# A change to a kernel

A Trainium2 kernel in Tile. Each change is traced through the code before it is run; then its result is given, and at the end why.

## The inputs

From the reference program:

~~~python
D_MODEL = 1024
BATCH = 1
SEQ = 512
DEPTH = 2
GRID_W = 64
CTX_LEN = 256
HEAD_DIM = 64
ROPE_BASE = 10000.0
NEG_INF = -1e30
EPS = 1e-6
POOL_WINDOWS = (2, 4, 8, 16)
POOL_GROUPS = 4
POOL_GROUP_DIM = 64
POOL_W = POOL_GROUPS * POOL_GROUP_DIM
NA_HEADS = 4
NA_ROWS = 8
NA_COLS = 16
NA_W = NA_HEADS * HEAD_DIM
SWA_HEADS = 4
SWA_KV_HEADS = 2
SWA_WINDOW = 128
SWA_BLOCK = 128
MLA_HEADS = 4
MLA_Q_RANK = 256
MLA_KV_RANK = 128
MLA_NOPE = 64
MLA_ROPE = 32
MLA_V = 64
MLA_Q_BLOCK = 128
MLA_SCALE = (MLA_NOPE + MLA_ROPE) ** -0.5
N_BRANCH = 4
BRANCH_W = 256
FFN_HIDDEN = -(-8 * D_MODEL // (3 * 256)) * 256
OFF_NA_K = 0
OFF_NA_V = OFF_NA_K + NA_W
OFF_SWA_K = OFF_NA_V + NA_W
OFF_SWA_V = OFF_SWA_K + SWA_KV_HEADS * HEAD_DIM
OFF_MLA_CKV = OFF_SWA_V + SWA_KV_HEADS * HEAD_DIM
OFF_MLA_KR = OFF_MLA_CKV + MLA_KV_RANK
KV_COLS = OFF_MLA_KR + MLA_ROPE
OFF_NA_Q = KV_COLS
OFF_SWA_Q = OFF_NA_Q + NA_W
OFF_MLA_CQ = OFF_SWA_Q + SWA_HEADS * HEAD_DIM
F32 = jnp.float32
def setup_inputs(seed: int = 0) -> dict:
    key = jax.random.key(seed)
    ks = jax.random.split(key, 24)
    D = D_MODEL
    L = DEPTH
    def nrm(k, shape, s):
        return jax.random.normal(k, shape, F32) * s
    return {
        "x": nrm(ks[0], (BATCH, SEQ, D), 1.0),
        "c": nrm(ks[1], (BATCH, D), 1.0),
        "ctx": nrm(ks[2], (BATCH, CTX_LEN, D), 1.0),
        "c_ctx": nrm(ks[3], (D,), 1.0),
        "ada_w": nrm(ks[4], (L, D, 6 * D), D ** -0.5),
        "ada_b": nrm(ks[5], (L, 6 * D), 0.01),
        "norm1_g": 1.0 + nrm(ks[6], (L, D), 0.1),
        "norm2_g": 1.0 + nrm(ks[7], (L, D), 0.1),
        "w_in": nrm(ks[8], (L, D, IN_COLS), D ** -0.5),
        "pool_w": nrm(ks[9], (L, POOL_GROUPS, POOL_GROUP_DIM, POOL_GROUP_DIM), POOL_GROUP_DIM ** -0.5),
        "pool_scale": 1.0 + nrm(ks[10], (L, POOL_W), 0.1),
        "na_rpb": nrm(ks[11], (L, NA_HEADS, 2 * NA_ROWS - 1, 2 * NA_COLS - 1), 0.1),
        "swa_sink": nrm(ks[12], (L, SWA_HEADS), 0.5),
        "mla_q_norm": 1.0 + nrm(ks[13], (L, MLA_Q_RANK), 0.1),
        "mla_kv_norm": 1.0 + nrm(ks[14], (L, MLA_KV_RANK), 0.1),
        "mla_w_uq": nrm(ks[15], (L, MLA_Q_RANK, MLA_HEADS * (MLA_NOPE + MLA_ROPE)), MLA_Q_RANK ** -0.5),
        "mla_w_uk": nrm(ks[16], (L, MLA_KV_RANK, MLA_HEADS, MLA_NOPE), MLA_KV_RANK ** -0.5),
        "mla_w_uv": nrm(ks[17], (L, MLA_KV_RANK, MLA_HEADS, MLA_V), MLA_KV_RANK ** -0.5),
        "w_branch": nrm(ks[18], (L, N_BRANCH, BRANCH_W, D), BRANCH_W ** -0.5),
        "w_out": nrm(ks[19], (L, D, D), D ** -0.5),
        "ffn_w1": nrm(ks[20], (L, D, FFN_HIDDEN), D ** -0.5),
        "ffn_w3": nrm(ks[21], (L, D, FFN_HIDDEN), D ** -0.5),
        "ffn_w2": nrm(ks[22], (L, FFN_HIDDEN, D), FFN_HIDDEN ** -0.5),
        "final_norm_g": 1.0 + nrm(ks[23], (D,), 0.1),
    }
def setup_inputs(seed=0):
    import zlib
    import numpy as np
    out = dict(_drawn_inputs(seed))
    spreads = {}
    factors = {'ada_b': 2.736, 'na_rpb': 8.0, 'swa_sink': 8.0, 'mla_q_norm': 8.0, 'mla_kv_norm': 3.281}
    for name, (base, spread) in spreads.items():
        noise = np.random.default_rng([zlib.crc32(name.encode()), seed]).standard_normal(out[name].shape)
        drawn = base * np.exp(spread * noise) if base else spread * noise
        out[name] = jnp.asarray(drawn.astype(out[name].dtype))
    for name, factor in factors.items():
        out[name] = (out[name] * factor).astype(out[name].dtype)
    return out
~~~

## The kernel

This version passes the check below. Parts that the changes do not touch are left out, as marked.

~~~python
from collections import deque
from contextlib import ExitStack, nullcontext
import numpy as np
import concourse.bass as bass
import concourse.tile as tile
from concourse import mybir
from concourse.masks import make_identity
from concourse._compat import with_exitstack
F32 = mybir.dt.float32
F32R = mybir.dt.float32r
I32 = mybir.dt.int32
AF = mybir.ActivationFunctionType
# ... lines 13 to 16 left out
D = 1024
NX = 512
NC_ = 256
NT = NX + NC_
KD = D // 128
# ... lines 22 to 32 left out
class Stream:
    def __init__(self):
        self.jobs, self.gen, self.job, self.late = deque(), None, None, []
    def add(self, run, load=None):
# ... lines 37 to 42 left out
    def defer(self, us, fn, key=None):
        self.late.append([us, fn, key])
    def need(self, *keys):
        while any(e[2] in keys for e in self.late):
            e = next(e for e in self.late if e[2] in keys)
            self.late.remove(e)
            e[1]()
    def flush(self):
        while self.late:
            self.late.pop(0)[1]()
    def step(self):
        if self.gen is None:
# ... lines 55 to 62 left out
        if us is None:
            self.job["done"], self.gen = True, None
            return 0.0
        for e in list(self.late):
            e[0] -= us
            if e[0] <= 0 and e in self.late:
                self.late.remove(e)
                e[1]()
        return us
    def until(self, job, late=True):
        while not job["done"]:
            self.step()
        if late:
            self.flush()
    def drain(self):
        while self.step() is not None:
            pass
        self.flush()
    def drive(self, gen):
        credit = 0.0
        for want in gen:
            credit += want
            while credit > 0:
                us = self.step()
                if us is None:
                    break
                credit -= us
@with_exitstack
def kernel_body(ctx: ExitStack, tc: tile.TileContext, a: dict, out: bass.AP):
    nc = tc.nc
    cp = ctx.enter_context(tc.tile_pool(name="cp", bufs=1))
    hp = ctx.enter_context(tc.tile_pool(name="hp", bufs=1))
    xp = ctx.enter_context(tc.tile_pool(name="xp", bufs=1))
    wp = ctx.enter_context(tc.tile_pool(name="wp", bufs=1))
    rp = ctx.enter_context(tc.tile_pool(name="rp", bufs=1))
    tp = ctx.enter_context(tc.tile_pool(name="tp", bufs=1))
    pp = ctx.enter_context(tc.tile_pool(name="pp", bufs=1, space=PSUM))
# ... lines 100 to 103 left out
        return rp.tile(shape, dtype, tag=tag, name=name, bufs=RBUFS[tag])
    def tmp(shape, dtype, name):
        return tp.tile(shape, dtype, tag="t", name=name, bufs=7)
    def psum(tag, name, n=512):
        return pp.tile([128, 512], F32, tag=tag, name=name, bufs={"mm": 3, "sc": 2, "tr": 2, "pv": 1}[tag])[:, :n]
    def act_copy(o, i, scale=1.0):
        nc.scalar.activation(out=o, in_=i, func=AF.Copy, scale=scale)
    def sub_hi(o, i, hi):
        nc.vector.tensor_tensor(out=o, in0=i, in1=hi.bitcast(F32), op=ALU.subtract)
    def mm3(ps, ah, al, bh, bl, start, stop):
        nc.tensor.matmul(ps, ah, bh, start=start, stop=False)
        nc.tensor.matmul(ps, ah, bl, start=False, stop=False)
        return nc.tensor.matmul(ps, al, bh, start=False, stop=stop).ins
    def split_w(raw, shape, name, tiles=None):
        hi, lo = tiles or (wp.tile(shape, F32R, tag="w" + t, name=name + t, bufs=4) for t in ("hi", "lo"))
        act_copy(hi, raw)
        cur["lo"].tensor_tensor(out=lo, in0=raw, in1=hi.bitcast(F32), op=ALU.subtract)
        return hi, lo
    def load_w(src, shape, name, tiles=None):
        raw = wp.tile(shape, F32, tag="wraw", name=name + "r", bufs=3)
        nc.sync.dma_start(raw, src)
        return split_w(raw, shape, name, tiles)
    def slab(w, c0, name, r0=0, kn=KD, keep=None):
        out = []
        for k in range(0, kn, 4):
            n = min(4, kn - k)
            src = w[r0 + 128 * k:r0 + 128 * (k + n), c0:c0 + 128].rearrange("(k p) c -> p k c", p=128)
            tiles = [big(keep, [128, n, 128], F32R, name + t) for t in ("hi", "lo")] if keep else None
            out.append((*load_w(src, [128, n, 128], name, tiles), k, n))
        return out
    def block(src, shape, name):
        tiles = [wp.tile(shape, F32R, tag="wb" + t, name=name + t, bufs=2) for t in ("hi", "lo")]
        return load_w(src, shape, name, tiles)
    st = Stream()
    cur = {"ada": None, "side": 0.0, "credit": 0.0, "groups": 0, "after": None, "lo": nc.gpsimd, "wants": (1.3, 2.0, 1.3, 1.4)}
    def mm_piece(ps, w, h, piece, step=4):
        kn = w[-1][2] + w[-1][3]
        s0, s1 = piece
        for hi, lo, k0, n in w:
            for j in range(n):
                hh, hl = h[k0 + j]
                cur["pe"] = mm3(ps, hi[:, j, :], lo[:, j, :], hh[:, s0:s1], hl[:, s0:s1], k0 + j == 0, k0 + j == kn - 1)
                if (j + 1) % step and j < n - 1:
                    continue
                cur["credit"] += cur["side"]
                while cur["credit"] >= 1:
                    cur["credit"] -= 1
                    ada_run(1)
                yield min(n, step) * 3 * (s1 - s0) / 2400
    def together(ps, ws, piece):
        for us in zip(*(mm_piece(p, w, cur["h"], piece, 1) for p, w in zip(ps, ws))):
            yield sum(us)
    def feat_job(w, c0, name, pieces, post):
        def run(ws):
            for p in pieces:
                ps = psum("mm", "ps_" + name, p[1] - p[0])
                yield from mm_piece(ps, ws, cur["h"], p)
                post(ps, p)
        return st.add(run, lambda: slab(w, c0, name))
    ident = cp.tile([128, 128], F32, name="ident")
    make_identity(nc, ident)
    ones = cp.tile([128, 128], F32, name="ones")
    nc.vector.memset(ones, 1.0)
    quads = cp.tile([128, 128], F32, name="quads")
    nc.vector.tensor_reduce(out=quads[:, 0:32], in_=ident.rearrange("p (q i) -> p i q", q=4), axis=AX.X, op=ALU.add)
    for q in range(1, 4):
        nc.vector.tensor_copy(quads[:, 32 * q:32 * q + 32], quads[:, 0:32])
    swm = cp.tile([128, 384], F32, name="swm")
    pedge = cp.tile([128, 2, 17], F32, name="pedge")
    sinkb = cp.tile([128, 2, 4], F32, name="sinkb")
    cols = cp.tile([128, 128], F32, name="cols")
    cols2 = cp.tile([128, 10], F32, name="cols2")
    mods = [cp.tile([128, 48, 2], F32, name=f"mod{l}") for l in range(2)]
    csp = cp.tile([128, KD, 4], F32R, name="csp")
    cs32 = cp.tile([128, KD, 2], F32, name="cs32")
    def c_ada(l, b):
        return cols[:, 48 * l + b:48 * l + b + 4]
    def c_norm(which, l, m):
        c0 = 96 + 16 * which + 8 * l + m
        return cols[:, c0:c0 + 4]
    def c_pool(l, i):
        return cols2[:, 2 * l + i:2 * l + i + 1]
# ... lines 186 to 190 left out
    def load_c():
        cr = tmp([8, 2, 128], F32, "cr")
# ... lines 193 to 195 left out
    def load_rows(parts):
        rows = tmp([128, 128], F32, "rows")
        n = 0
        for src in parts:
# ... lines 200 to 202 left out
    def turn_rows(rows, n, dst):
        ps = psum("sc", "ps_rows", n)
        nc.tensor.transpose(ps, rows[:n, :], ident[:n, :n])
        nc.vector.tensor_copy(dst, ps)
    def silu_c(cr):
        ct = tmp([8, 2, 128], F32, "ct")
# ... lines 209 to 211 left out
        ps = psum("sc", "ps_c", 16)
        for j in range(2):
            nc.tensor.transpose(ps[:, 8 * j:8 * j + 8], ct[:, j, :], ident[:8, :8])
        src = ps.rearrange("p (j k) -> p k j", j=2)
        nc.vector.tensor_copy(cs32, src)
        act_copy(csp[:, :, 0:2], src)
        sub_hi(csp[:, :, 2:4], src, csp[:, :, 0:2])
    def ada_cols(l, b0, src, nj):
# ... lines 220 to 228 left out
        kind, m = divmod(b0, KD)
        if kind in (1, 4):
            nc.vector.scalar_tensor_tensor(out=v, in0=v, scalar=1.0, in1=wide(c_norm(kind // 4, l, m)), op0=ALU.add, op1=ALU.mult)
        elif kind in (2, 5):
# ... lines 233 to 236 left out
    def ada_start():
        groups = (0, 8, 4, 12)
        steps = [(b0, k) for b0 in groups for k in range(KD)]
        w = {}
        def prepare(i):
# ... lines 242 to 247 left out
            w[i] = [rp.tile([128, 512], F32R, tag=t, name="ada" + t, bufs=3) for t in ("ph", "pl")]
            if i % 4 == 3:
                nc.vector.tensor_copy(w[i][0], raw)
            else:
                act_copy(w[i][0], raw)
            nc.vector.tensor_tensor(out=w[i][1], in0=raw, in1=w[i][0].bitcast(F32), op=ALU.subtract)
# ... lines 254 to 256 left out
        for i, (b0, k) in enumerate(steps):
            prepare(i + 4)
            if k == 0:
                ps = psum("tr", "ps_ada")
            wi = w.pop(i)
            n = 2 if i < 16 else 4
            if n == 2:
                nc.tensor.matmul(ps[0:2, :], cs32[:, k, :], wi, start=(k == 0), stop=(k == KD - 1))
            else:
                nc.tensor.matmul(ps[0:4, :], csp[:, k, :], wi[0], start=(k == 0), stop=False)
                nc.tensor.matmul(ps[0:4, :], csp[:, k, :], wi[1], start=False, stop=(k == KD - 1))
            yield
            if k == KD - 1:
                row = tmp([n, 512], F32, "adar")
                act_copy(row, ps[0:n, :])
                yield
                ps2 = psum("tr", "ps_adat", 4 * n)
# ... lines 274 to 283 left out
    def ada_rest():
        groups = [(0, b) for b in range(16, 48, 4)] + [(1, b) for b in range(0, 48, 4)]
        raws, loaded = {}, 0
        def load(n):
            nonlocal loaded
            while loaded < min(n, KD * len(groups)):
                (l, b0), k = groups[loaded // KD], loaded % KD
# ... lines 291 to 293 left out
        def finish(l, b0, nj, part):
            ps = psum("pv", "ps_ada", 32)
# ... lines 296 to 298 left out
            cur["groups"] += 1
        load(3)
        yield
        for i in range(KD * len(groups)):
            (l, b0), k = groups[i // KD], i % KD
# ... lines 304 to 306 left out
            if k == 0:
                acc = [psum("sc", "adaacc") for _ in range(nj)]
            if k == 2:
                ada_flush()
            with tc.issue_after(cur["after"]) if cur["after"] else nullcontext():
                for j in range(nj):
                    c = cs32[:, k, j:j + 1]
                    if k == 0:
                        nc.vector.tensor_scalar(out=acc[j], in0=raw, scalar1=c, scalar2=None, op0=ALU.mult)
                    else:
                        nc.vector.scalar_tensor_tensor(out=acc[j], in0=raw, scalar=c, in1=acc[j], op0=ALU.mult, op1=ALU.add)
            yield
            if k == KD - 1:
                part = cp.tile([128, 2, 16], F32, tag="adapart", name="adapart", bufs=1)
                for j in range(nj):
                    t = tmp([128, 512], F32, "adat")
                    nc.vector.transpose(t, acc[j])
                    nc.vector.tensor_reduce(out=part[:, j, :], in_=t.rearrange("p (c i) -> p c i", i=32), axis=AX.X, op=ALU.add)
                    if j == nj - 1:
                        cur["ada"] = lambda l=l, b0=b0, nj=nj, part=part: finish(l, b0, nj, part)
                    yield
        ada_flush()
    def ada_flush():
        if cur["ada"]:
            cur.pop("ada")()
            cur["ada"] = None
    def ada_all():
        yield from ada_start()
        yield from ada_rest()
    ada = ada_all()
    def ada_until(n):
        while cur["groups"] + (cur["ada"] is not None) < n:
            next(ada)
        ada_flush()
    def ada_run(n):
# ... lines 342 to 353 stand in the diff
            V.scalar_tensor_tensor(out=y, in0=t, scalar=1.5, in1=y, op0=ALU.add, op1=ALU.mult)
        return y
    def newton_col(v):
        hv, y, t = (cp.tile([128, 1], F32, tag=f"nc{c}", name=f"nc{c}", bufs=2) for c in "vyt")
        V = nc.vector
        V.tensor_scalar(out=t.bitcast(I32), in0=v.bitcast(I32), scalar1=1, scalar2=None, op0=ALU.logical_shift_right)
        V.tensor_scalar(out=y.bitcast(I32), in0=t.bitcast(I32), scalar1=-1, scalar2=0x5F3759DF, op0=ALU.mult, op1=ALU.add)
        V.tensor_scalar(out=hv, in0=v, scalar1=-0.5, scalar2=None, op0=ALU.mult)
        for _ in range(3):
            V.tensor_scalar(out=t, in0=y, scalar1=y, scalar2=hv, op0=ALU.mult, op1=ALU.mult)
            V.tensor_scalar(out=y, in0=t, scalar1=1.5, scalar2=y, op0=ALU.add, op1=ALU.mult)
        return y
    def square_add(acc, src, first):
        if first:
            nc.scalar.activation(out=acc, in_=src, func=AF.Square)
        else:
            sq = tmp([128, src.shape[1]], F32, "nsq")
            nc.scalar.activation(out=sq, in_=src, func=AF.Square)
# ... lines 372 to 381 stand in the diff
        cur["last"] = i.ins
        return dg
    def rstd_rows(dg, n, tag="sc"):
        ps = psum(tag, "ps_rstd", n)
        nc.tensor.matmul(ps, ones, dg, start=True, stop=True)
        return ps
    class Norm:
        def __init__(self, l, which, n):
            self.b = (0, 8) if which == 1 else (24, 32)
            self.l = l
            self.acc = big("c", [128, n], F32, "acc")
            self.dg = {}
        def squares(self, m, piece):
            s0, s1 = piece
            square_add(self.acc[:, s0:s1], cur["x"][m][:, s0:s1], m == 0)
        def stats(self, piece):
            s0, s1 = piece
            self.dg[piece] = rstd_diag(self.acc[:, s0:s1], s1 - s0, 1.0 / D)
        def apply(self, piece):
            s0, s1 = piece
            n, cond = s1 - s0, 0 if s0 < NX else 1
# ... lines 403 to 418 stand in the diff
    def new_x(name, n):
        return [xp.tile([128, n], F32, name=f"{name}{k}", tag=f"x{k}") for k in range(KD)]
    def x_half(t, j):
        rows = a["x"][0, 128 * t:128 * t + 128] if t < 4 else a["ctx"][0, 128 * (t - 4):128 * (t - 3)]
        return rows[:, 512 * j:512 * j + 512]
    def transposed(tiles, k, piece, name):
        s0, s1 = piece
        ps = psum("mm", name, s1 - s0)
        for t in range(s0 // 128, s1 // 128):
            nc.tensor.transpose(ps[:, 128 * t - s0:128 * t - s0 + 128], tiles[t][:, 128 * k:128 * k + 128], ident)
        return ps
    tm0 = []
    def load_tm(raw, l, k):
        for o, c0, n in ((0, O_NA_V, 256), (256, O_SWA_V, 128), (384, O_KR, 32)):
            nc.sync.dma_start(raw[:, o:o + n], a["w_in"][l][128 * k:128 * k + 128, c0:c0 + n])
    cur["h"] = new_h(0, 4)
    cr = load_c()
    rows = load_rows([rows_of(a[n]) for n in ("ada_b", "norm1_g", "norm2_g")])
    xt = []
    for t in range(6):
        xt.append([big("y" if t < 4 else "c", [128, 512], F32, "xt") for _ in range(2)])
        for j in range(2):
            nc.sync.dma_start(xt[t][j], x_half(t, j))
    for g in range(2):
        if g == 1:
            for k in range(3):
                raw = wp.tile([128, 416], F32, tag="wraw", name="tmr", bufs=3)
                load_tm(raw, 0, k)
                tm0.append(raw)
        for j in range(2):
            for k in range(KD):
# ... lines 450 to 459 left out
    for t0 in (0, 2, 4):
        for t in (t0, t0 + 1):
            for j in range(2):
                sq = tmp([128, 512], F32, "sq")
# ... lines 464 to 471 left out
        r = newton(ssum[:, c], 2, 1.0 / D)
# ... lines 473 to 476 left out
    def turn_xn(k, c):
        s0, s1 = (PL, PC)[c]
        ps = transposed([t[k // 4] for t in xt], k % 4, (s0, s1), "ps_xt")
        if c == 0:
            act_copy(xn[k][:, s0:s1], ps)
        else:
            nc.vector.tensor_copy(xn[k][:, s0:s1], ps)
    def start_h(k):
        for c, (s0, s1) in enumerate((PL, PC)):
            t = tmp([128, s1 - s0], F32, "nh")
            nc.vector.tensor_scalar(out=t, in0=xn[k][:, s0:s1], scalar1=mods[0][:, 8 + k, c:c + 1],
                                    scalar2=mods[0][:, k, c:c + 1], op0=ALU.mult, op1=ALU.add)
            hi, lo = (t_[:, s0:s1] for t_ in cur["h"][k])
            act_copy(hi, t)
            nc.gpsimd.tensor_tensor(out=lo, in0=t, in1=hi.bitcast(F32), op=ALU.subtract)
    ada_run(1)
    for k in range(KD):
        turn_xn(k, 0)
    ada_run(10)
    for k in range(KD):
        turn_xn(k, 1)
        ada_run(1)
    ada_run(2)
# ... lines 500 to 505 left out
    for l in range(2):
        last = l == 1
        w_in = a["w_in"][l]
        pieces = (PL,) if last else (PL, PC)
        split = ((0, 256), (256, 512)) if last else (PL, PC)
        TQ = NX if last else NT
        vst = dp.tile([NT, 384], F32, name=f"vst{l}")
        merged = [None] * KD
        mh = [None] * KD
        def pair(tag, n, name):
            return [big(tag, [128, n], F32R, name + t) for t in "hl"]
        kr = cp.tile([128, 6, 32], F32, name="kr", tag="kr")
        def tm_jobs():
# ... lines 519 to 526 left out
            def run(k, w):
                if k == 0:
                    ps.extend(psum(("mm", "mm", "mm", "sc", "sc", "tr" if last else "pv")[t], "ps_tm", 416) for t in range(6))
                hh, hl = cur["h"][k]
                for t in range(6):
                    c = slice(128 * t, 128 * t + 128)
                    mm3(ps[t], hh[:, c], hl[:, c], w[0], w[1], k == 0, k == KD - 1)
                yield 18 * 416 / 2400
                if k == KD - 1:
                    for t in range(6):
                        v = tmp([128, 416], F32, "tmv")
                        act_copy(v, ps[t])
                        nc.vector.tensor_copy(kr[:, t, :], v[:, 384:416])
                        nc.scalar.dma_start(vst[128 * t:128 * t + 128, :], v[:, 0:384])
            return [st.add(lambda w, k=k: run(k, w), lambda k=k: load(k)) for k in range(KD)]
        def load_v(src_fn, wait, key):
            raw = big("c", [128, 6, 2, 64], F32, "vraw")
            vs = []
            def halves():
                for e in range(2):
                    v = big("v", [128, 6, 128], F32R, "v")
                    act_copy(v[:, :, 0:64], raw[:, :, e, :])
# ... lines 549 to 566 left out
        def pool_job(i, ys):
            y, w_ = [], []
            def weights():
                if not w_:
                    if i == 1:
                        st.need("pool0")
                    wr = tmp([128, 128], F32, "pwr")
# ... lines 574 to 576 left out
                    w_.extend(cp.tile([128, 128], F32R, tag="pw" + t, name="pw" + t) for t in "hl")
                    act_copy(w_[0], wr)
                    sub_hi(w_[1], wr, w_[0])
                return w_
            def post(ps, piece):
# ... lines 582 to 589 left out
                act_copy(b0[:, 8:n + 8], ps)
                prev, lo, hi, both = b0, 1, n + 16, (1, 3)[i]
                for j in range((2, 4)[i]):
# ... lines 593 to 596 left out
                    else:
                        q = 1 << (j - 1)
                        lo, hi = lo + q, hi - q
                        x0, x1 = prev[rows, lo - q:hi - q], prev[rows, lo + q:hi + q]
                    nc.vector.tensor_tensor(out=dst[rows, lo:hi], in0=x0, in1=x1, op=ALU.add)
                    if j >= both:
                        act_copy(dst[0:64, 8:n + 8], prev[0:64, 8:n + 8])
# ... lines 604 to 606 left out
                nc.vector.scalar_tensor_tensor(out=m, in0=prev[:, 8:n + 8], scalar=pedge[:, i, 16:17], in1=u, op0=ALU.mult, op1=ALU.subtract)
                for e, c0 in ((0, 0), (8, n - 8)):
                    c = slice(c0, c0 + 8)
                    nc.vector.tensor_tensor(out=m[:, c], in0=prev[:, c0 + 8:c0 + 16], in1=pedge[:, i, e:e + 8], op=ALU.mult)
                    nc.vector.tensor_tensor(out=m[:, c], in0=m[:, c], in1=u[:, c], op=ALU.subtract)
                mhi, mlo = y[0][:, s0:s1], y[1][:, s0:s1]
                def halves():
                    w = weights()
                    act_copy(mhi, m)
                    sub_hi(mlo, m, mhi)
                    st.defer(2.0, lambda: project_(w), f"pool{i}")
                def project_(w):
                    ps2 = psum("pv", "ps_pw", n)
                    with tc.issue_after(cur["pe"]):
                        mm3(ps2, w[0], w[1], mhi, mlo, True, True)
                    sc = c_pool(l, i)
                    nc.scalar.activation(out=mhi, in_=ps2, func=AF.Copy, scale=sc)
                    nc.vector.scalar_tensor_tensor(out=mlo, in0=ps2, scalar=sc, in1=mhi.bitcast(F32), op0=ALU.mult, op1=ALU.subtract)
                st.defer(20.0, halves, f"pool{i}")
            return O_POOL + 128 * i, post
        def pool_jobs(ys):
            jobs = [pool_job(i, ys) for i in range(2)]
            if not last:
                return [feat_job(w_in, c0, "pool", pieces, post) for c0, post in jobs]
            def run(ws):
                ps = [psum("mm", "ps_pool") for _ in jobs]
# ... lines 633 to 636 left out
        def gate_job(i, y, m, before=None):
# ... lines 638 to 640 left out
            def run(w):
# ... lines 642 to 649 left out
                for s0, s1 in pieces:
                    n = s1 - s0
                    pg = psum("mm", "ps_gate", n)
                    yield from mm_piece(pg, w[0], cur["h"], (s0, s1))
                    py = psum("tr" if i == 3 else "mm", "ps_y", n)
                    for k in range(2):
                        mm3(py, w[1][0][:, k, :], w[1][1][:, k, :], y[k][0][:, s0:s1], y[k][1][:, s0:s1], k == 0, k == 1)
                    t = tmp([128, n], F32, "gt")
# ... lines 658 to 664 left out
                    if i == 3:
                        act_copy(mh[m][0][:, s0:s1], mg)
# ... lines 667 to 681 left out
        W_T0, W_T1, W_TR, W_PV = cur["wants"]
        def attend(heads):
            def turn(ps, ch, res):
# ... lines 685 to 690 left out
                for g0 in range(0, len(jobs), 4):
                    grp = jobs[g0:g0 + 4]
                    n = 128 * len(grp)
                    tr = psum("tr", "tr", n)
                    for j, (qi, c0) in enumerate(grp):
                        nc.tensor.transpose(tr[:, 128 * j:128 * j + 128], ps[qi][0][:, c0:c0 + 128], ident)
                    ph, pl = (rp.tile([128, 512], F32R, tag=t, name=t, bufs=3)[:, :n] for t in ("ph", "pl"))
                    act_copy(ph, tr)
                    sub_hi(pl, tr, ph)
# ... lines 700 to 702 left out
            def product(ch, where, probs, out):
                acc = psum("pv", "pv", 256)
# ... lines 705 to 728 left out
        def two_heads(y, head_of, view):
            box = []
            def out(e, acc):
# ... lines 732 to 735 left out
                act_copy(yf[r], acc[o])
                nc.vector.tensor_tensor(out=yf[r], in0=acc[r], in1=yf[r], op=ALU.add)
                if e == 1:
                    dst, i = view(y[0], yf)
                    act_copy(dst, i)
# ... lines 741 to 751 left out
        def ctx_att(score, v, e, sink=None, scale=1.0):
            def tile_p(i):
                s = psum("sc", "sc", 256)
# ... lines 755 to 757 left out
                if sink is not None:
# ... lines 759 to 762 left out
                nc.scalar.activation(out=p[:, :256], in_=s, func=AF.Exp, bias=nm, scale=scale, accum_out=sm)
                if sink is not None:
                    ex = stat("ex")
                    nc.scalar.activation(out=ex, in_=sink, func=AF.Exp, bias=nm)
# ... lines 767 to 771 left out
        def split_k(ps, piece, kd, kl, grid):
            s0, s1 = piece
            for e in range(2):
# ... lines 775 to 779 left out
                act_copy(dst[0], src)
                sub_hi(dst[1], src, dst[0])
                act_copy(kd[e][o, s0:s1], kd[e][r, s0:s1].bitcast(F32))
                nc.vector.tensor_copy(kl[e][o, s0:s1], kl[e][r, s0:s1].bitcast(F32))
        def split_q(ps, piece, q, grid):
            s0, s1 = piece
            for e in range(2):
# ... lines 787 to 792 left out
                act_copy(h_, src, 0.125)
                nc.vector.scalar_tensor_tensor(out=l_, in0=src, scalar=0.125, in1=h_.bitcast(F32), op0=ALU.mult, op1=ALU.subtract)
# ... lines 795 to 813 left out
        def na_bias(hd, nam):
            raw = tmp([128, 8, PADW], F32, "braw")
# ... lines 816 to 819 left out
            bt = big("c", [128, 3, 32, 8], F32, "bias")
# ... lines 821 to 824 left out
            st.defer(6.0, add, f"bias{hd // 2}")
            return bt
        def na_heads(pr, k, q, v, bias, y):
            kd, kl = k[0:2], k[2:4]
            def tile_p(e, b):
                st.need(f"bias{pr}")
                k0, nk, vv = NA_BLK[b]
                n = nk + NC_
                s = psum("sc", "sc")
# ... lines 834 to 837 left out
                nc.vector.tensor_tensor_reduce(out=p[:, :nk], in0=s[:, :nk], in1=bias[e][:, vv].rearrange("p j r -> p (j r)")[:, :nk],
# ... lines 839 to 843 left out
                nc.scalar.activation(out=p[:, nk:n], in_=s[:, nk:n], func=AF.Exp, bias=nm, accum_out=s2)
                nc.scalar.activation(out=p[:, :nk], in_=p[:, :nk], func=AF.Exp, bias=nm, accum_out=s1)
# ... lines 846 to 862 left out
            if not last:
                heads += two_heads(y, lambda e: ctx_att(lambda ps, i: qk(ps, q[e], NX + 128 * i, kd[e], kl[e], NX, NC_), v, e), nat_view(NX))
            return heads
        def rope_job(c0, name, pieces_, tab, post):
            def rotate(ps, piece):
# ... lines 868 to 870 left out
                f, t = tmp([128, 512], F32, "rf"), tmp([128, 512], F32, "rt")
                for r in range(0, 128, 32):
                    act_copy(t[r:r + 32], ps[r ^ 32:(r ^ 32) + 32])
# ... lines 874 to 894 left out
        def swa_heads(g, kd, kl, q, v, y):
            def tile_p(e, b):
# ... lines 897 to 900 left out
                sl, sx = psum("sc", "sc", nk), psum("sc", "sc", NC_)
# ... lines 902 to 912 left out
                nc.scalar.activation(out=p[:, nk:n], in_=sx, func=AF.Exp, bias=nm, accum_out=s2)
                nc.scalar.activation(out=p[:, :nk], in_=p[:, :nk], func=AF.Exp, bias=nm, accum_out=s1)
                nc.scalar.activation(out=ex, in_=sink, func=AF.Exp, bias=nm)
# ... lines 916 to 927 left out
            if not last:
# ... lines 929 to 931 left out
        def slab_uq(pr):
# ... lines 933 to 935 left out
            wh, wl = (wp.tile([128, 2, 2, 128], F32R, name="wq" + t, tag="w" + t, bufs=4) for t in ("hi", "lo"))
            for o0, i0, n in ((0, 0, 96), (96, 80, 16), (112, 64, 16)):
                for k in range(2):
                    act_copy(wh[:, k, :, o0:o0 + n], raw[:, k, :, i0:i0 + n])
                    sub_hi(wl[:, k, :, o0:o0 + n], raw[:, k, :, i0:i0 + n], wh[:, k, :, o0:o0 + n])
            return wh, wl
        def rope_keys():
            krt = tmp([128, 2, 4, 16], F32, "krt")
            nc.sync.dma_start(krt, a["k_kr"])
            t1, t2 = (tmp([128, 4, 16], F32, "krx") for _ in range(2))
# ... lines 946 to 950 left out
            nc.vector.tensor_tensor(out=x1, in0=x1, in1=t2, op=ALU.subtract)
            nc.vector.tensor_tensor(out=x2, in0=x2, in1=cs, op=ALU.mult)
            nc.vector.tensor_tensor(out=x2, in0=x2, in1=t1, op=ALU.add)
        def rope_rows_job(kt):
            def run(_):
                kt.extend([new_k(2), new_k(2)])
                for s0, s1 in (PL, PC):
                    ps = psum("sc", "ps_kr", s1 - s0)
                    for i in range(s0 // 128, s1 // 128):
                        nc.tensor.transpose(ps[0:32, 128 * i - s0:128 * i - s0 + 128], kr[:, i, :], ident)
                    act_copy(kt[0][0][64:96, s0:s1], ps[0:32])
# ... lines 962 to 966 left out
        def rms_jobs(c0, dst, pieces_, name):
            box, acc_ = [], {}
            def keep(i, ps, piece):
# ... lines 970 to 973 left out
                hi, lo = (t[:, s0:s1] for t in box[i])
                act_copy(hi, ps)
                sub_hi(lo, ps, hi)
                if i == 0:
                    acc_[piece] = tmp([128, n], F32, "nacc")
# ... lines 979 to 982 left out
                def stats():
                    dg = rstd_diag(acc, n, 1.0 / (128 * len(box)))
                    def rest():
                        rstd = rstd_rows(dg, n)
                        for j, b in enumerate(box):
                            hi, lo = (t[:, s0:s1] for t in b)
                            f = tmp([128, n], F32, "cf")
                            nc.vector.tensor_tensor(out=f, in0=hi.bitcast(F32), in1=lo.bitcast(F32), op=ALU.add)
                            nc.vector.scalar_tensor_tensor(out=f, in0=f, scalar=c_rms(l, len(box), j), in1=rstd, op0=ALU.mult, op1=ALU.mult)
                            act_copy(hi, f)
                            sub_hi(lo, f, hi)
# ... lines 994 to 997 left out
        def mla_q_job(pr, tab, cq):
            qs = []
            def run(wq):
                for e in range(2):
                    q = new_q()
                    qs.append(q)
                    for s0, s1 in pieces:
                        n = s1 - s0
                        ps = psum("tr", "ps_uq", n)
# ... lines 1007 to 1009 left out
                        if s0 == 0:
                            f, t = tmp([128, 512], F32, "qf"), tmp([128, 512], F32, "qt")
# ... lines 1012 to 1015 left out
                        act_copy(q[0][0:96, s0:s1], src)
# ... lines 1017 to 1019 left out
        def mla_k_job(pr, ck, kt):
            def run(wk):
                for s0, s1 in (PL, PC):
                    ps = psum("mm", "ps_uk", s1 - s0)
                    mm3(ps, wk[0], wk[1], ck[0][:, s0:s1], ck[1][:, s0:s1], True, True)
                    for e in range(2):
                        r = slice(64 * e, 64 * e + 64)
                        act_copy(kt[e][0][0:64, s0:s1], ps[r])
# ... lines 1028 to 1030 left out
        def mla_v_job(ck, vs):
            def run(wv):
                vs.extend(big("v", [128, 6, 128], F32R, "v") for _ in range(4))
                for t0 in range(0, 6, 2):
                    ps = psum("sc", "ps_uv").rearrange("p (t c) -> p t c", t=2)
# ... lines 1036 to 1038 left out
                    for e in range(4):
                        act_copy(vs[e][:, t0:t0 + 2, 0:64], ps[:, :, 64 * e:64 * e + 64])
# ... lines 1041 to 1044 left out
        def mla_heads(qs, kt, v, y):
# ... lines 1046 to 1048 left out
            def tile_p(e, b):
                sl, sx = psum("sc", "sc"), psum("sc", "sc", NC_)
# ... lines 1051 to 1059 left out
                nc.scalar.activation(out=p[:, :NX], in_=sl, func=AF.Exp, bias=nm, scale=MLA_SCALE, accum_out=s1)
                nc.scalar.activation(out=p[:, NX:NT], in_=sx, func=AF.Exp, bias=nm, scale=MLA_SCALE, accum_out=s2)
# ... lines 1062 to 1070 left out
            if not last:
                heads += two_heads(y, lambda e: ctx_att(lambda ps, i: qk3(ps, e, NX + 128 * i, NX, NC_), v, e, None, MLA_SCALE), nat_view(NX))
            return heads
        def mix():
# ... lines 1075 to 1077 left out
            bias, v = [], []
            def after_tm():
                v.extend((na_v(0, 4.0), na_v(1, 20.0)))
                rope_keys()
                cur["lo"] = nc.gpsimd
            if not last:
                cur["lo"] = nc.vector
                tm = tm_jobs()
                for k in range(4):
                    ada_run((10, 10, 0, 0)[k])
                    st.until(tm[k], False)
                for k in range(4, KD):
# ... lines 1090 to 1108 left out
            bias = [na_bias(e, nam) for e in range(2)]
            st.until(jk, False)
            v0, v1 = v
            st.defer(24.0, lambda: bias.extend(na_bias(2 + e, nam) for e in range(2)), "bias")
# ... lines 1113 to 1115 left out
            st.drive(attend(na_heads(0, k0, q0, v0, bias[0:2], y_na[0])))
# ... lines 1117 to 1123 left out
            st.need("bias")
            _, qs0 = swa_q_job(0, tab)
            jc, ck = rms_jobs(O_CKV, lambda: [pair("c", NT, "ck")], (PL, PC), "ckv")
            for m in range(5, KD):
                g = gate_job(0, y_pool, m)
            st.drive(attend(na_heads(1, k1, q1, v1, bias[2:4], y_na[1])))
# ... lines 1130 to 1155 left out
            for m in range(5, KD):
# ... lines 1157 to 1168 left out
        def turn_x(m):
# ... lines 1170 to 1173 left out
            if last:
                nc.sync.dma_start(x, xst[m])
                return
            for s0, s1 in (PL, PC):
                ps = psum("mm", "ps_xt", s1 - s0)
# ... lines 1179 to 1181 left out
                act_copy(x[:, s0:s1], ps)
        def before(m):
            if m == 1 and not last:
                cur["side"] = 1.4
            if m:
                turn_x(m - 1)
            if not last and m % 2 == 1 and m < 7:
                load_x(m // 2 + 1)
        def side_on(_):
            if not last:
                load_x(0)
            return
            yield
        st.add(side_on)
        for m in range(KD):
            gate_job(3, y_mla, m, before)
        def side_one(_):
            turn_x(KD - 1)
            if not last:
                ada_until(2)
            return
            yield
        st.add(side_one)
        def project_jobs(w, name, h_, b, new_norm, first, rest, r0=0, kn=KD):
            kept = {}
            nm = {}
            def add_x(ps, m, p):
                s0, s1 = p
                c = 0 if s0 < NX else 1
                x = cur["x"][m][:, s0:s1]
                nc.vector.scalar_tensor_tensor(out=x, in0=ps, scalar=mods[l][:, b + m, c:c + 1], in1=x, op0=ALU.mult, op1=ALU.add)
                if new_norm:
                    if not nm:
                        nm[0] = new_norm()
                    st.defer(1.5, lambda: nm[0].squares(m, p), p)
            def go(m, w_, ps_):
                for p in ps_:
                    ps = psum("tr" if b == 16 and p != first else "mm", "ps_" + name, p[1] - p[0])
                    yield from mm_piece(ps, w_, h_, p)
                    add_x(ps, m, p)
            def run(m, w_):
# ... lines 1223 to 1230 stand in the diff
                    st.defer(2.0, stats)
                    st.defer(5.5, apply, "norm")
            def stats():
                st.need(first)
                nm[0].stats(first)
            def apply():
                cur["h"] = new_h()
                nm[0].apply(first)
            def tail(m):
                yield from go(m, kept[m], rest)
                if m == KD - 1:
                    st.need("norm")
            for m in range(KD):
                keep = "y" if new_norm and rest and m in (4, 5) else None
                j = st.add(lambda w_, m=m: run(m, w_), lambda m=m, keep=keep: slab(w, 128 * m, name, r0, kn, keep))
            if new_norm and rest:
                for m in range(4, KD):
                    j = st.add(lambda _, m=m: tail(m))
            return j, nm
        _, nm2 = project_jobs(a["w_out"][l], "wo", mh, 16, lambda: Norm(l, 2, TQ), split[0], split[1:])
        def swiglu(g, p1, p3, p):
            s0, s1 = p
            t = tmp([128, s1 - s0], F32, "ft")
            nc.scalar.activation(out=t, in_=p1, func=AF.Tanh, scale=0.5)
            nc.vector.scalar_tensor_tensor(out=t, in0=t, scalar=1.0, in1=p1, op0=ALU.add, op1=ALU.mult)
            nc.vector.tensor_tensor(out=t, in0=t, in1=p3, op=ALU.mult)
            act_copy(g[0][:, s0:s1], t)
            sub_hi(g[1][:, s0:s1], t, g[0][:, s0:s1])
        def first_ffn_jobs(g):
            held = {}
            def first(w):
                held[0] = w
                g.append(pair("q", TQ, "g"))
                ps = [psum("mm", "ps_w13", split[0][1] - split[0][0]) for _ in range(2)]
                st.defer(1.0, stats, "stats")
                yield from together(ps, w, split[0])
                st.need("stats")
                nm2[0].apply(split[1])
                swiglu(g[0], *ps, split[0])
            def stats():
                st.need(split[1])
                nm2[0].stats(split[1])
            def one(i, q, w=None):
                if w:
                    held[1 + i] = w
                if i == 0 and q == 0:
                    g.append(pair("q", TQ, "g"))
                held["ps", i] = psum("mm", "ps_w13", split[q][1] - split[q][0])
                yield from mm_piece(held["ps", i], held[1 + i], cur["h"], split[q])
                if i:
                    swiglu(g[1], held["ps", 0], held["ps", 1], split[q])
                    if q == 0:
                        cur["side"] = 0.0 if last else 0.75
                        cur["after"] = cur["last"]
            def second(_):
                ps = [psum("mm", "ps_w13", split[1][1] - split[1][0]) for _ in range(2)]
                yield from together(ps, held[0], split[1])
                swiglu(g[0], *ps, split[1])
            st.add(first, lambda: [slab(a[n][l], 0, "w13", keep="y") for n in ("ffn_w1", "ffn_w3")])
            for i, n in enumerate(("ffn_w1", "ffn_w3")):
                st.add(lambda w, i=i: one(i, 0, w), lambda n=n: slab(a[n][l], 128, "w13"))
            for i in range(2):
                st.add(lambda _, i=i: one(i, 1))
            st.add(second)
        def ffn_jobs(c0, g, j):
            p1 = {}
            def run1(w):
                for p in pieces:
                    p1[p] = psum("mm", "ps_w1", p[1] - p[0])
                    yield from mm_piece(p1[p], w, cur["h"], p)
            def run3(w):
                g.append(pair("qkvc"[j // 2], TQ, "g"))
                for p in pieces:
                    ps = psum("mm", "ps_w3", p[1] - p[0])
                    yield from mm_piece(ps, w, cur["h"], p)
                    swiglu(g[j], p1[p], ps, p)
            st.add(run1, lambda: slab(a["ffn_w1"][l], c0, "w1"))
            st.add(run3, lambda: slab(a["ffn_w3"][l], c0, "w3"))
        xtok, rows = [[None] * 2 for _ in range(4)], {}
        def gate_rows():
            for n in "gf":
                rows[n] = [big("c", [128, 512], F32, "row" + n) for _ in range(2)]
            for j in range(2):
                nc.sync.dma_start(rows["f"][j], a["final_norm_g"][512 * j:512 * j + 512].rearrange("(o c) -> o c", o=1).broadcast_to([128, 512]))
                dg = tmp([128, 512], F32, "dg")
                for b in range(4):
                    c = 40 + 4 * j + b
                    nc.vector.tensor_scalar(out=dg[:, 128 * b:128 * b + 128], in0=ident, scalar1=mods[1][:, c, 0:1], scalar2=None, op0=ALU.mult)
                act_copy(rows["g"][j], rstd_rows(dg, 512))
        def turn_back(t, j):
            xtok[t][j] = big("y", [128, 512], F32, "xtok")
            ps = psum("mm", "ps_xb")
            for k in range(4):
                nc.tensor.transpose(ps[:, 128 * k:128 * k + 128], cur["x"][4 * j + k][:, 128 * t:128 * t + 128], ident)
            act_copy(xtok[t][j], ps)
# ... lines 1326 to 1333 left out
        def final_jobs(g, r0, n):
            late, acc = [], []
# ... lines 1336 to 1344 left out
            def add_x(t, j):
                x = xtok[t][j]
                p = tmp([128, 512], F32, "fp")
# ... lines 1348 to 1356 left out
            def run0(k, w):
                cur["lo"] = nc.vector
                late.append(load(1, k, [hp.tile([128, 512], F32R, name="w2t", tag=f"h{c}{k}") for c in "hl"]))
                cur["lo"] = nc.gpsimd
                if k == 0:
                    acc.extend(psum(("mm", "mm", "mm", "sc")[t], "ps_w2t") for t in range(4))
# ... lines 1363 to 1369 left out
            def run1(t):
                acc[t] = psum(("sc", "tr", "tr", "pv")[t], "ps_w2t")
                for k in range(n):
                    yield product(t, k, late[k])
# ... lines 1374 to 1376 left out
                r = newton_col(v)
                for j in range(2):
                    x = xtok[t][j]
                    if t < 2 or j == 0:
                        act_copy(x, x, r)
                    else:
                        nc.vector.tensor_scalar(out=x, in0=x, scalar1=r, scalar2=None, op0=ALU.mult)
                    (nc.sync, nc.scalar)[j].dma_start(out[0, 128 * t:128 * t + 128, 512 * j:512 * j + 512], x)
            ssq = cp.tile([128, 12], F32, tag="ssq", name="ssq")
            for k in range(n):
                st.add(lambda w, k=k: run0(k, w), lambda k=k: load(0, k))
            for t in range(4):
                st.add(lambda _, t=t: run1(t))
        hc0 = 0
        for part in PARTS:
            g = []
            end = hc0 + part == NH
            for j in range(part):
                if hc0 + j == 0:
                    first_ffn_jobs(g)
                elif hc0 + j > 1:
                    ffn_jobs(128 * (hc0 + j), g, j)
                if end and last:
                    turn_back_job(j, part)
            if end and last:
                final_jobs(g, 128 * hc0, part)
                break
            make = (lambda: Norm(1, 1, NT)) if end else None
            j, nm = project_jobs(a["ffn_w2"][l], "w2", g, 40, make, PL, pieces[1:], 128 * hc0, part)
            hc0 += part
        if last:
# ... lines 1408 to 1415 stand in the diff
    st.drain()
_INS = ["x", "c", "ctx", "c_ctx", "ada_w", "ada_b", "norm1_g", "norm2_g", "w_in", "pool_w", "pool_scale", "na_rpb", "swa_sink",
        "mla_q_norm", "mla_kv_norm", "mla_w_uq", "mla_w_uk", "mla_w_uv", "w_branch", "w_out", "ffn_w1", "ffn_w3", "ffn_w2",
        "final_norm_g"]
_OUTS = [((1, 512, 1024), "float32")]
def _angles(n, dim):
    t = np.arange(n)
    nf = dim // 4
    inv = np.power(np.float32(10000.0), (-np.arange(nf, dtype=np.float32) / np.float32(nf)).astype(np.float32)).astype(np.float32)
    row, col = (t // GRID_W).astype(np.float32), (t % GRID_W).astype(np.float32)
    ang = np.concatenate([row[:, None] * inv, col[:, None] * inv], axis=-1).astype(np.float64)
    return np.cos(ang).astype(np.float32), np.sin(ang).astype(np.float32)
def _constants():
    f = np.float32
    k = {}
    ch, sh = _angles(NX, 64)
    p = np.arange(128) % 64
    sgn = np.where(p < 32, -1, 1).astype(f)
    k["k_rope"] = np.stack([ch[:, p % 32].T, sh[:, p % 32].T * sgn[:, None]], axis=1).astype(f)
    cr, sr = _angles(NX, 32)
    m = np.ones((128, NX), f)
    j = np.arange(32)
    m[64:96] = cr[:, j % 16].T
    m[96:128] = sr[:, j % 16].T * np.where(j < 16, -1, 1).astype(f)[:, None]
    k["k_mrope"] = m
    k["k_kr"] = np.stack([t.reshape(4, 128, 16).transpose(1, 0, 2) for t in (cr, sr)], axis=1).astype(f)
    nam = np.full((128, 3, 32), -1e30, f)
    c16 = np.arange(128) // 8
    for v, (blk, first, nj) in enumerate(((0, 0, 24), (1, 8, 32), (3, 40, 24))):
        cq = 16 * blk + c16
        lo = np.clip(cq - 8, 0, 48)
        kc = first + np.arange(nj)
        ok = (kc[None] >= lo[:, None]) & (kc[None] < lo[:, None] + 16)
# ... lines 1449 to 1464 left out
def kernel(**inputs):
# ... lines 1466 to 1476 left out
    for i, (shape, dtype) in enumerate(_OUTS):
        outs.append(nc.dram_tensor(f"out_{i}_dram", shape, mybir.dt.from_np(np.dtype(dtype)), kind="ExternalOutput").ap())
# ... lines 1479 to 1482 left out
~~~

## The check

Each version is built for the chip and then run in the instruction-level simulator with its race detector on. The run must end, and the outputs must be finite and agree with the reference within bounds. A version can fail by a data race, a semaphore race, a deadlock, NaN or inf, wrong values, a read of memory that it has not written, or a refusal by the build. The simulator fills memory that was never written with NaN and refuses most reads of bytes that still belong to an earlier tile. Tile gives a tile its slot at its first write; tiles of one tag take their slots in the order in which the code first writes them, while other ready work may be reordered; a deadlock over slots is found when the kernel is built.

## Change 1, to the kernel above

~~~diff
--- before.py
+++ after.py
@@ -342,12 +342,15 @@
         for _ in range(n):
             if next(ada, 0) == 0:
                 return
-    def newton(src, n, mean):
+    def newton(src, n, mean, room=None):
         v, y, t = (cp.tile([128, 8], F32, tag=f"nw{c}", name=f"nw{c}", bufs=2)[:, :n] for c in "vyt")
+        g = t
+        if room is not None:
+            y, g = room[:, 0:n], room[:, n:2 * n]
         V = nc.vector
         V.tensor_scalar(out=v, in0=src, scalar1=mean, scalar2=EPS, op0=ALU.mult, op1=ALU.add)
-        V.tensor_scalar(out=t.bitcast(I32), in0=v.bitcast(I32), scalar1=1, scalar2=None, op0=ALU.logical_shift_right)
-        V.tensor_scalar(out=y.bitcast(I32), in0=t.bitcast(I32), scalar1=-1, scalar2=0x5F3759DF, op0=ALU.mult, op1=ALU.add)
+        V.tensor_scalar(out=g.bitcast(I32), in0=v.bitcast(I32), scalar1=1, scalar2=None, op0=ALU.logical_shift_right)
+        V.tensor_scalar(out=y.bitcast(I32), in0=g.bitcast(I32), scalar1=-1, scalar2=0x5F3759DF, op0=ALU.mult, op1=ALU.add)
         for _ in range(3):
             V.scalar_tensor_tensor(out=t, in0=y, scalar=-0.5, in1=v, op0=ALU.mult, op1=ALU.mult)
             V.tensor_tensor(out=t, in0=t, in1=y, op=ALU.mult)
@@ -372,10 +375,10 @@
             nc.vector.tensor_tensor(out=acc, in0=acc, in1=sq, op=ALU.add)
     def rstd_diag(acc, n, mean):
         nt = n // 128
-        ps = psum("tr", "ps_ssq", 2 * nt)
+        ps = psum("tr", "ps_ssq", 6 * nt)
         for t in range(nt):
             nc.tensor.matmul(ps[:, 2 * t:2 * t + 2], acc[:, 128 * t:128 * t + 128], ones[:, 0:2], start=True, stop=True)
-        r = newton(ps, 2 * nt, mean)
+        r = newton(ps[:, 0:2 * nt], 2 * nt, mean, ps[:, 2 * nt:6 * nt])
         dg = tmp([128, n], F32, "dg")
         for t in range(nt):
             i = nc.vector.tensor_scalar(out=dg[:, 128 * t:128 * t + 128], in0=ident, scalar1=r[:, 2 * t:2 * t + 1], scalar2=None, op0=ALU.mult)
@@ -403,16 +406,11 @@
             rstd = rstd_rows(self.dg[piece], n, "tr")
             for k in range(KD):
                 sh, sc = (mods[self.l][:, b + k, cond:cond + 1] for b in self.b)
-                t = tmp([128, n], F32, "nh")
+                t = psum("sc", "nh", n)
                 nc.vector.scalar_tensor_tensor(out=t, in0=cur["x"][k][:, s0:s1], scalar=sc, in1=rstd, op0=ALU.mult, op1=ALU.mult)
                 hh, hl = (t_[:, s0:s1] for t_ in cur["h"][k])
-                if k % 2:
-                    nc.scalar.activation(out=t, in_=t, func=AF.Identity, bias=sh)
-                    act_copy(hh, t)
-                    (nc.gpsimd if k == 1 else nc.vector).tensor_tensor(out=hl, in0=t, in1=hh.bitcast(F32), op=ALU.subtract)
-                else:
-                    nc.scalar.activation(out=hh, in_=t, func=AF.Identity, bias=sh)
-                    nc.vector.scalar_tensor_tensor(out=hl, in0=t, scalar=sh, in1=hh.bitcast(F32), op0=ALU.add, op1=ALU.subtract)
+                nc.scalar.activation(out=hh, in_=t, func=AF.Identity, bias=sh)
+                nc.vector.scalar_tensor_tensor(out=hl, in0=t, scalar=sh, in1=hh.bitcast(F32), op0=ALU.add, op1=ALU.subtract)
     def new_h(k0=0, k1=KD):
         return [(hp.tile([128, NT], F32R, name=f"hh{k}", tag=f"hh{k}"), hp.tile([128, NT], F32R, name=f"hl{k}", tag=f"hl{k}"))
                 for k in range(k0, k1)]
@@ -1223,8 +1221,11 @@
                 late = new_norm and rest and m >= 4
                 if late:
                     kept[m] = w_
-                if late and m == KD - 1 and not last and b == 16:
+                if not last and b == 16 and m == KD - 1:
                     ada_until(6)
+                    cur["side"] = 0.0
+                elif new_norm and b == 40 and m == 0:
+                    ada_run(1000)
                     cur["side"] = 0.0
                 yield from go(m, w_, (first,) if late else (first, *rest))
                 if late and m == KD - 1:
@@ -1408,8 +1409,6 @@
             break
         st.until(j)
         norm = nm[0]
-        ada_run(1000)
-        cur["side"] = 0.0
         xst = dp.tile([KD, 128, NX], F32, name="xst")
         for k in range(KD):
             nc.scalar.dma_start(xst[k], cur["x"][k][:, 0:NX])
~~~

### Trace

1. Inventory of the diff.
 - `newton` gains `room`: `y` and a scratch `g` may be slices of a given tile; int32 work goes through `g`.
 - `rstd_diag`: `ps_ssq` (tag "tr") widens from 2·nt to 6·nt columns; columns 2nt..6nt become `room`.
 - `Norm.apply`: `nh` moves from SBUF tag "t" (7 slots) to PSUM tag "sc" (2 slots); the odd-`k` branch and its gpsimd subtract go.
 - `project_jobs.run`: the `ada_until(6)` condition loses `late`; a branch `new_norm and b == 40 and m == 0` runs `ada_run(1000)` and sets side to 0.
 - The `ada_run(1000)` and side reset after `st.until(j)` are removed.

2. `newton` shapes. With nt = 4, n = 8 and `room` is 16 columns: `y` = 0:8, `g` = 8:16. With nt = 2, n = 4 and room is 8. Everything fits in one 512-column bank. `g` is written by the shift before `y` reads it, and `y` is written before the loop reads it. No unwritten read.

3. Is any VectorE instruction given two PSUM tensors? The Trainium skill's PSUM page says the second would be read as zeros. `t = y * -0.5 * v`: `y` PSUM, `v` SBUF. `t = t*y`: `t` SBUF. `y = (t+1.5)*y`: one PSUM input. `y` from `g`: one. `dg` takes `ident` with `r` as pointer scalar, and pointer scalars do not count. Int32 and fp32 writes are 4-byte. These operands close.

4. Does VectorE writing the `ps_ssq` bank hurt the sums? The matmuls into columns 0:2nt are finished before `v` reads them, and no matmul accumulates there afterwards. The tile lives until the last `dg` instruction; `rstd_rows` comes later in code, so its "tr" request waits on nothing behind it.

5. `apply` operands. First instruction: `cur["x"]` SBUF, `rstd` PSUM, output `nh` PSUM, fp32. ScalarE reads `nh` and writes `hh`. The last instruction takes `nh` PSUM and `hh` SBUF. GpSimd no longer touches `t`, which would be illegal in PSUM. Values equal the even branch of before.

6. Who else holds "sc"? `acc = [psum("sc", "adaacc") for _ in range(nj)]` in `ada_rest` is held over the yields of a group: 8 for `k`, then one per `j` after each `nc.vector.transpose(t, acc[j])`. With nj = 2 it owns both slots. `mods` has two condition columns and layer 0 uses both, so nj = 2 is expected; its line is left out. Is `ada` between groups whenever `apply` is emitted?

7. Layer 0 into layer 1. The new branch exhausts `ada` at `m == 0` of the last w2 projection, before `Norm(1, 1, NT)` is applied at `m == KD - 1`. Accumulators are dead there and for all of layer 1. The removed late call is covered by this one, and `mods[1]` is finished earlier. This place closes.

8. Norm 2 of layer 0. At `m == 7` of wo, `ada_until(6)` loops only while `groups + (ada is not None) < 6`. If the count is already 6 or more it leaves a half-done group alone. How far has `ada` come?
 - Side becomes 1.4 in `before(1)`. Each `mm_piece` over a KD slab yields twice (two groups of four).
 - gate 3, m = 1..7, two pieces: 7·4 = 28 yields, if `before` runs ahead of the pieces.
 - wo, m = 0..3: 4·4 = 16. m = 4..6, first piece only: 3·2 = 6.
 - Total 50 yields, nominally 70 ada steps. In floating point, credit goes 0.4, 0.8, 0.2, 0.6, then 1.9999999999999996, so that fifth yield runs one step, and the deficit grows by the same sign each cycle: 69 steps.

9. Where did those steps begin? Printed calls before: 1 + 10 + 8 + 2 = 21, then 10 + 10 in `mix`, 41 in all. `ada_start` has 4 groups with 8 yields and a row yield printed; parts are left out. A start-up yield plus 10 per group gives exactly 41 and fits 21 being needed after two groups. Then `load(3); yield` takes one of the 69, leaving 68 = six groups of 10 plus 8. In group seven all eight `k` are accumulated, and neither `transpose(t, acc[j])` is emitted. `groups` is 6, since `ada_flush` ran at `k == 2`. So `ada_until(6)` does nothing, and both "sc" slots remain with `adaacc`.

10. Sensitivity. If the rest's first yield were taken in `mix`, 69 = 6·10 + 9: one accumulator is live and the other slot can serve all `nh` tiles in turn. If the groups of `ada_start` were one yield shorter, the count would land in the second `k` of group eight, again with both live. A clean boundary needs an exact multiple of 10.

11. Can the scheduler get out by reordering when both are live? `nh` needs a release of one `adaacc`, which needs its transpose. Its output `adat` is of tag "t". Side stays 0 until `one(1, 0)` ends, so in code `adat` stands behind the `ft` tiles of `swiglu` in `first`. Tiles of a tag are first written in code order; `ft` needs the w13 matmuls, these need `cur["h"]`, which needs `nh`. The circle closes: nh → adaacc release → adat → ft → h → nh. Before the change `nh` was in tag "t" and `rstd` in "tr", so a frozen group did no harm.

12. Remaining: in `ada_run(1000)` at w2's `m == 0`, `adaacc` takes "sc" while the projection uses "mm"; `finish` uses "pv". Nothing holds these behind it. `rms_jobs` takes "sc" for `rstd_rows` while side is 0 and, on the count of step 9, no group is open.

13. Weighing. Arithmetic, operand rules and first writes hold. The exposed place is `psum("sc", "nh", n)` in layer 0's norm 2, guarded only by an `ada_until(6)` that the count shows already satisfied in mid-group. The best count leaves both slots held and a slot deadlock found at the build. The doubt is in the left-out lines that fix the yield count. The forecast is a deadlock.

Verdict before the run: it deadlocks (chance of passing: 39 in 100).

### Result

The version deadlocked.

~~~text
DeadlockException: Deadlock detected!
Tile nh_8855 (needed by I-8856, InstTensorScalarPtr from kernel.py::410) is waiting for a slot of tag 'sc' of pool 'pp' (bufs=2); all of that tag's slots are held by adaacc_8575, adaacc_8576.
Tile w1hi_9225 (needed by I-9227, InstActivation from kernel.py::110) is waiting for a slot of tag 'whi' of pool 'wp' (bufs=4); all of that tag's slots are held by w13hi_8958, w13hi_8964, w13hi_9086, w13hi_9092.
Tile adaraw_9247 (needed by I-9248, InstDMACopy from kernel.py::292) is waiting for a slot of tag 'p' of pool 'rp' (bufs=3); all of that tag's slots are held by adaraw_8594, adaraw_9199, adaraw_9240.
If the tiles on a line above must be live at the same time, raise bufs= for their tag or give some of them another tag.
  line 1478, in kernel: with tile.TileContext(nc) as tc:
~~~

## Why change 1 failed

Another version passed the same check. Against the failing version:

~~~diff
--- before.py
+++ after.py
@@ -135,7 +135,7 @@
         tiles = [wp.tile(shape, F32R, tag="wb" + t, name=name + t, bufs=2) for t in ("hi", "lo")]
         return load_w(src, shape, name, tiles)
     st = Stream()
-    cur = {"ada": None, "side": 0.0, "credit": 0.0, "groups": 0, "after": None, "lo": nc.gpsimd, "wants": (1.3, 2.0, 1.3, 1.4)}
+    cur = {"ada": None, "cap": 6, "side": 0.0, "credit": 0.0, "groups": 0, "after": None, "lo": nc.gpsimd, "wants": (1.3, 2.0, 1.3, 1.4)}
     def mm_piece(ps, w, h, piece, step=4):
         kn = w[-1][2] + w[-1][3]
         s0, s1 = piece
@@ -148,7 +148,8 @@
                 cur["credit"] += cur["side"]
                 while cur["credit"] >= 1:
                     cur["credit"] -= 1
-                    ada_run(1)
+                    if cur["groups"] + (cur["ada"] is not None) < cur["cap"]:
+                        ada_run(1)
                 yield min(n, step) * 3 * (s1 - s0) / 2400
     def together(ps, ws, piece):
         for us in zip(*(mm_piece(p, w, cur["h"], piece, 1) for p, w in zip(ps, ws))):
@@ -1281,7 +1282,7 @@
                 if i:
                     swiglu(g[1], held["ps", 0], held["ps", 1], split[q])
                     if q == 0:
-                        cur["side"] = 0.0 if last else 0.75
+                        cur["side"], cur["cap"] = 0.0 if last else 0.75, 99
                         cur["after"] = cur["last"]
             def second(_):
                 ps = [psum("mm", "ps_w13", split[1][1] - split[1][0]) for _ in range(2)]
~~~

`Norm.apply` now takes `t = psum("sc", "nh", n)`, and "sc" has two slots. In layer 0, `ada_rest` takes both with `acc = [psum("sc", "adaacc") for _ in range(nj)]` and frees them only when `nc.vector.transpose(t, acc[j])` has run after `k == KD - 1`.

Side steps run through the gate and wo jobs until `m == KD - 1` sets `cur["side"] = 0.0`. There `ada_until(6)` sets only a minimum: with six or more groups counted it does nothing and leaves an opened group unfinished. nh_8855 then needs a slot held by adaacc_8575 and adaacc_8576. Their transposes come in code only after `one(1, 0)` restarts the side work. That job's matmuls need `cur["h"]`, which the `nh` tiles produce. The waiting w1hi_9225 and adaraw_9247 belong to the same stall. The rule comes from the message and the code: a tile gets no slot while earlier tiles of its tag hold them all.

The repair starts `"cap": 6`, tests it before `ada_run(1)`, and raises it to 99 once `one(1, 0)` is done. Side work thus stops with six groups finished and no accumulator open, which cures the fault. In the passing kernel before the change `nh` used tag "t", so a frozen group blocked nothing.

On a chip. The build stops while the instructions are being ordered, so no program exists and nothing reaches a chip.

The trace in hindsight. Steps 8, 9 and 11 decided it: a minimum already met, both slots held, and a circle through `cur["h"]`.

Step 9's exact count rested on left-out lines of `ada_start`; the 50 yields of step 8 recount correctly.

Step 11's link through `adat` and `ft` is not named by the message, which shows the raw loads already stuck. The result settles the doubt about a clean group boundary.

To carry over. When a temporary moves to a PSUM tag shared with a background generator, check where the generator can be paused with its accumulators live. A loop that guarantees only a minimum number of finished groups does not ensure a pause between groups.
